# A change to a kernel

A Trainium2 kernel in raw Bass. Each change is traced through the code before it is run; then its result is given, and at the end why.

## The inputs

From the reference program:

~~~python
D_MODEL = 2048
BATCH = 1
SEQ = 256
DEPTH = 1
HEAD_DIM = 128
N_MIX_HEADS = D_MODEL // HEAD_DIM
A_HEADS = N_MIX_HEADS // 4
B_HEADS = (N_MIX_HEADS - A_HEADS) // 2
C_HEADS = N_MIX_HEADS - A_HEADS - B_HEADS
A_DK = HEAD_DIM
A_DV = HEAD_DIM
A_W = A_HEADS * A_DK
B_W = B_HEADS * HEAD_DIM
C_W = C_HEADS * HEAD_DIM
MIX_W = A_W + B_W + C_W
IN_SPLITS = [A_W, A_W, A_W, A_W, B_W, B_W, B_W, B_HEADS, C_W, C_W, C_W]
IN_COLS = sum(IN_SPLITS)
A_CHUNK = 64
B_Q_BLOCK = 128
C_BLOCK = 256
C_TOPK = 3
C_Q_BLOCK = 64
D_FF = 5632
CONV_W = 3
PLE_DIM = 256
EPS = 1e-6
TINY = 1e-30
NEG = -1e30
MIX_WIDTH = D_MODEL
BLOCK = 128
SWA_HEADS = 16
SWA_KV_HEADS = 2
SWA_HEAD_DIM = 64
SWA_GROUP = SWA_HEADS // SWA_KV_HEADS
WINDOW = 128
REL_BUCKETS = 32
REL_MAX_DIST = 128
MLA_HEADS = 8
MLA_Q_RANK = 384
MLA_KV_RANK = 128
MLA_NOPE_DIM = 128
MLA_ROPE_DIM = 64
MLA_V_DIM = 128
MLA_QK_DIM = MLA_NOPE_DIM + MLA_ROPE_DIM
ROPE_THETA = 10000.0
D_FF_2 = 4 * D_MODEL
OFF_SWA_Q = 0
def setup_inputs(seed=0):
    out = dict(first_inputs(seed))
    for name, value in second_inputs(seed + 1).items():
        if name != "x":
            out[name + "_2"] = value
    return out
def setup_inputs(seed=0):
    import zlib
    import numpy as np
    out = dict(_drawn_inputs(seed))
    spreads = {}
    factors = {'attn_norm': 3.946,
     'fox_bf': 4.395,
     'hgrn_onorm': 8.0,
     'fox_qnorm': 8.0,
     'fox_knorm': 8.0,
     'moba_qnorm': 8.0,
     'moba_knorm': 8.0,
     'ffn_norm': 4.233,
     'conv_b': 8.0,
     'ple_norm': 64.0,
     'b_mod_2': 5.096,
     'attn_norm_g_2': 8.0,
     'swa_sinks_2': 200.0,
     'rel_bias_2': 12.301,
     'mla_q_norm_g_2': 31.587,
     'mla_kv_norm_g_2': 38.469,
     'mlp_norm_g_2': 22.836,
     'final_norm_g_2': 21.845}
    for name, (base, spread) in spreads.items():
        noise = np.random.default_rng([zlib.crc32(name.encode()), seed]).standard_normal(out[name].shape)
        drawn = base * np.exp(spread * noise) if base else spread * noise
        out[name] = __import__('jax').numpy.asarray(drawn.astype(out[name].dtype))
    for name, factor in factors.items():
        out[name] = (out[name] * factor).astype(out[name].dtype)
    return out
~~~

## The kernel

This version passes the check below. Parts that the changes do not touch are left out, as marked.

~~~python
from contextlib import ExitStack
import numpy as np
import concourse.bass as bass
from concourse import mybir
F32 = mybir.dt.float32
F32R = mybir.dt.float32r
ACT = mybir.ActivationFunctionType
ALU = mybir.AluOpType
AX = mybir.AxisListType
P = 128
T = 256
DM = 2048
KB = DM // P
# ... lines 14 to 27 left out
CH = 8
# ... lines 29 to 43 left out
NMOD = 2 * 6 * KB
# ... lines 45 to 47 left out
for _name, _k in (("attn", 16), ("ffn", 16), ("ple", 16), ("attn2", 16), ("mlp2", 16),
                  ("fq", 1), ("fk", 1), ("mq", 1), ("mk", 1), ("onorm", 1), ("lb", 4),
                  ("qn", 3), ("kvn", 1), ("bf", 1), ("sink", 16), ("eps", 1), ("bmod", 96), ("conv", 4 * (D_FF // P))):
# ... lines 51 to 62 left out
        before = dict(self.n)
# ... lines 64 to 85 left out
def build(nc, a):
    ctx = ExitStack()
    with ctx:
# ... lines 89 to 121 left out
        modp = at("modp", [P, NMOD], 186.25)
# ... lines 123 to 173 left out
        hs2 = [at("hs2a", [P, CH, 2, T], 128, F32R), at("hs2b", [P, CH, 2, T], 64, F32R)]
# ... lines 175 to 188 left out
        tap_col = lambda n, j, i: par[:, COLS["conv"][0] + 4 * (CH * n + j) + i:COLS["conv"][0] + 4 * (CH * n + j) + i + 1]
# ... lines 190 to 196 left out
        s_modu, s_mod = sem("mod_used"), sem("mod_ready")
# ... lines 198 to 232 left out
        s_xT, s_xtok, s_xa, s_last = map(sem, ("x_transposed", "x_by_token", "x_summed", "first_tokens_done"))
# ... lines 234 to 261 left out
            if kind == "full":
                return [(0, [(t, 8 * h + t) for t in range(8)], h == 0, h == 1)]
            if kind == "eight":
                return [(h, [(t, t) for t in range(8)], True, True)]
            if kind == "quad":
                return [(2 * h + b, [(4 * b + k, k) for k in range(4)], True, True) for b in range(2)]
            raise ValueError(kind)
        NBLK = {"full": 1, "eight": 2, "quad": 4}
        XPAIR = [xs[:, k, :, :] for k in range(KB)]
        XFFN = XPAIR[0:8] + [xc[:, k, :, :] for k in range(8)]
        XP = [px[:, k, :, :] for k in range(2)]
        XD = [xd[:, k, :, :] for k in range(KB)]
        XOF = {"attn": XPAIR, "ffn": XFFN, "ple": XPAIR, "attn2": XD, "mlp2": XD}
        SPLIT_COLS = {U_A + U_B - 1: (32, 64), FIRST["in2"][0] + U_IN2 - 1: (64, P)}
        XLAT = [xlat[:, k, :, :] for k in range(4)]
        XMIX = {"out": [xm[:, k, :, :] for k in range(KB // 2)] + XPAIR[8:16], "out2": XPAIR[8:16] + XPAIR[0:8]}
        SCALED = {"B": 3 * A_H, "C": 3 * A_H + 2 * B_H + 1}
        SCALED["out"] = SCALED["C"] + 2 * C_H
        SCALED["pleg"] = SCALED["out"] + 2 * (D_FF // P)
        SCALED["in2"] = SCALED["pleg"] + U_PLEG
        SCALED["ffn2"] = SCALED["in2"] + U_IN2
        hpairs = lambda buf, n=CH: [buf[:, j, :, :] for j in range(n)]
        EARLY_SUMS = 2
        FIRST_BLOCKS, ENTRY_SUMS = 4, {5: (0, 1), 6: (2,), 7: (3,)}
        MOD_UNIT = 5
        JOB_LAG = 3
        LEVELS = LVL + [128]
        FOX_V, FOX_J, MOBA_N = 7, 13, 2 * U_C - 9
        MIX_AT = 29
        HN_BANK = (4, 5, 7, 6)
        MOBA_J = 1
        REL_AT, VT_AT, LAT, SWA_EARLY = 24, 8, 21, 8
        MLA_J = 2
        SQ_EIGHT, SQ_QUAD, SQ_PLE = 5, 3, 10
        SUMS = lambda n: n + 3 if n else 0
        summed_to = lambda n, i=0: sqs[:, n % 2, :] if n else sqs[:, i, :]
        MERGES = lambda n: 3 * (n - 1) if n else 0
# ... lines 299 to 306 stand in the diff
        SWA_STEP = [9, 10, 12, 13, 15, 16, 18, 19, 24, 25, 27, 28, 30, 31, 33, 34, 35, 36, 37]
        swa_steps = lambda i: [s for s, at_half in enumerate(SWA_STEP) if at_half == i]
        mla_steps = lambda i: share(MLA_H + JOB_LAG, i, MLA_J, 2 * U_OUT - 1)
        out_taken = lambda steps, i: [j - JOB_LAG for j in steps(i) if j >= JOB_LAG]
        qt = lambda t: slice(t * P, (t + 1) * P)
        into = lambda j: strip[:, 2 * B_H - 1 - j:2 * B_H - 1 - j + P]
        spread = lambda j: pick[:, j:j + 1].to_broadcast([P, P])
        low_rows = lambda n: slice(32, 32 + n)
        acc_cols = lambda t, first, n: acc[t][first // 1024][:, first % 1024:first % 1024 + n]
        part = lambda t: slice(P * t, P * (2 * t + 1))
        keys = lambda t: P * (t + 1)
        TOK = {}
        for first, n, tile in ((8, A_H, vtok), (U_A + 2 * B_H, B_H, vfox), (U_A + U_B + 2 * C_H, C_H, vmoba)):
            for k in range(4):
                TOK[first + k] = (tile, 0, 512, k, 4)
            for k in range(n - 4):
                TOK[first + 4 + k] = (tile, 512, T, k, 2)
        TOK_BANKS = {512: 2, T: 1}
        assert all(n in (4, 6) for n in (A_H, B_H, C_H))
        def fox_job(h):
            return dict(scores=lambda t: [(sec[:, S0 + h, qt(t)], sec[:, S0 + B_H + h, 0:keys(t)]),
                                          (spread(h), fkey[:, 0:keys(t)])],
                        bias=causal, scale=1.0, slope=None, sink=None, row=lambda t: fqt[:, B_H * t + h:B_H * t + h + 1],
                        v=[vfox[:, q, h * P:(h + 1) * P] for q in range(2)], rows=slice(0, P), out=mix[:, A_H + h, :])
        def moba_job(h):
            return dict(scores=lambda t: [(sec[:, S1 + h, qt(t)], sec[:, S1 + C_H + h, 0:keys(t)])],
                        bias=dist, scale=None, slope=SLOPES[h], sink=None,
                        v=[vmoba[:, q, h * P:(h + 1) * P] for q in range(2)], rows=slice(0, P), out=mix[:, A_H + B_H + h, :])
        SWA_V, SWA_K, SWA_Q, CQ, CKV, KR = 0, (1, U_IN2), (2, 3, 4, 5, 10, 11, 12, 13), 6, 9, 14
        KR_HALF, KEY_ROWS = (KR, U_IN2), (slice(0, MLA_R), slice(MLA_R, P))
        QN, QR, KN, VN = 0, 8, 12, 20
        LATENT_BANKS = [2 if key else 1 for key in KEY_HALVES]
        FIRST_KEY = KEY_HALVES.index(1)
        _dst = [iter([lat[:, o + q:o + q + 2, :].rearrange("p a t -> p (a t)") for o, n in parts for q in range(0, n, 2)])
                for parts in (((QR, 4), (QN, 8)), ((VN, 8), (KN, 8)))]
        assert 168 == 148 + VN
# ... lines 343 to 402 left out
        def _(pool):
# ... lines 404 to 411 left out
            with pool.Fori(0, POOL_MODS // MOD_SLOTS - 1) as i:
                for n in range(MOD_SLOTS):
                    pool.wait_ge(s_modu, i * MOD_SLOTS + n + 1)
# ... lines 415 to 417 left out
            def mod_loads(m0, m1):
                for m in range(m0, m1):
                    pool.wait_ge(s_modu, m - MOD_SLOTS + 1)
# ... lines 421 to 436 left out
            mod_loads(POOL_MODS + 2 * MOD_SLOTS, NMOD)
# ... lines 438 to 445 left out
        def _(pe):
# ... lines 447 to 480 left out
            def unit(kind, src, xwait=None, between=None, joined=False, split=False, paired=False):
                if paired:
# ... lines 483 to 485 left out
                for half in range(2):
# ... lines 487 to 489 left out
                    pe.wait_ge(s_split if joined or split else s_round, c.val("h", hh + 1))
                    hi, lo = wh[:, hh % HS, :], wl[:, hh % HS, :]
                    for bi, tiles, first, last in gemm_blocks(kind, half):
# ... lines 493 to 495 left out
                        for n, (t, k) in enumerate(tiles):
# ... lines 497 to 501 left out
                            if split:
                                N = xh.shape[-1]
                                if joined:
# ... lines 505 to 508 left out
                            elif joined:
# ... lines 510 to 515 left out
                        if not joined and not split:
# ... lines 517 to 523 left out
            def token_unit(u, between):
                tile, at_col, width, e, of = TOK[u]
                ks = 1024 // width
                for half in range(2):
# ... lines 528 to 533 left out
                    for n in range(ks):
                        k = ks * (2 * e + half) + n
                        xh, xl = XPAIR[k][:, 0, :], XPAIR[k][:, 1, :]
# ... lines 537 to 637 left out
            def first_blocks():
                for h in range(2 * FIRST_BLOCKS):
# ... lines 640 to 646 left out
                    for g in range(2):
                        low = []
                        for k in range(4 * g, 4 * g + 4):
                            pair = XPAIR[8 * q + k]
# ... lines 651 to 667 left out
                        for k in low:
                            m = nc.tensor.matmul(PS[t][:, 0:T], lo[:, k * P:(k + 1) * P], XPAIR[k][:, 0, :], start=False, stop=False)
# ... lines 670 to 674 left out
            def projection(u, between):
                if u in TOK:
                    token_unit(u, between)
                else:
                    unit("full", XPAIR, between=between, split=u in SPLIT_COLS)
# ... lines 680 to 703 left out
            def eights(name, src, between):
                for u in range(U_OUT):
                    unit("eight", src[0:8], XS[name] if u == 0 else None, lambda q: between(2 * u + q))
                for u in range(U_OUT):
                    unit("eight", src[8:16], XS[name] + 8 if u == 0 else None, paired=0 < u < U_OUT - 2)
# ... lines 709 to 737 left out
            def x_by_token(i):
# ... lines 739 to 754 left out
            def ups(src, n=CH, name=None, late_sums=None, joined=False, paired=True, between=None):
                for j in range(n):
                    unit("full", src, XS[name] if name and j == 0 else None, joined=joined, paired=paired,
                         between=between and (lambda q: between(2 * j + q)))
                    if j == 1 and late_sums is not None:
                        square_sums(late_sums)
            ups(XFFN, name="ffn", late_sums=N_FFN, paired=False)
            ups(XFFN)
            for _ in range(NC1 - 1):
                ups(XFFN)
                down(hs)
                ups(XFFN)
            ups(XFFN, CH_LAST)
            down(hs)
            ups(XFFN, CH_LAST, paired=False, between=sums_back)
# ... lines 770 to 788 left out
            for u in range(KB // 4):
                unit("quad", hpairs(hs, CH_LAST), joined=True)
# ... lines 791 to 794 left out
            for u in range(U_PLEG):
                unit("full", XPAIR, XS["ple"] if u == 0 else None, lambda q: pleg(2 * u + q),
                     paired=u > 1 and u != REL_AT // 2)
# ... lines 798 to 824 left out
            for u in range(U_IN2):
                unit("full", XD, XS["attn2"] if u == 0 else None, lambda q: swa(2 * u + q), True, u == KR)
# ... lines 827 to 840 left out
                            m = nc.tensor.matmul(PS[4][:, k * T:(k + 1) * T], perm[:, o:o + P], ROPE[0], start=True, stop=True)
                        m.then_inc(s_pm, 1)
                    else:
                        nc.tensor.matmul(PS[4 + r % 2][:, 0:T], perm[:, 0:P], ROPE[r], start=True, stop=True).then_inc(s_pm, 1)
                if n == FIRST_KEY:
                    pe.wait_ge(s_cl, 4)
                hh, b, nb = c.n["h"], c.n["b"], LATENT_BANKS[n]
                pe.wait_ge(s_split, hh + 1)
                src = XLAT[3:4] if KEY_HALVES[n] else XLAT[0:3]
                for q in range(nb):
                    pe.wait_ge(s_evac, b + q - 3)
                    if n in VALUE_HALF:
                        out, xh, xl = PS[(b + q) % 4], src[0][:, 0, qt(q)], src[0][:, 1, qt(q)]
                        hi, lo = wh[:, hh % HS, 0:512], wl[:, hh % HS, 0:512]
                        nc.tensor.matmul(out[:, :], xh, hi, start=True, stop=False)
                        nc.tensor.matmul(out[:, :], xh, lo, start=False, stop=False)
                        m = nc.tensor.matmul(out[:, :], xl, hi, start=False, stop=True)
                        continue
                    for r in range(2):
                        out = PS[(b + q) % 4][:, r * T:(r + 1) * T]
                        for k, pair in enumerate(src):
                            t = (2 * q + r) * len(src) + k
                            hi, lo = wh[:, hh % HS, t * P:(t + 1) * P], wl[:, hh % HS, t * P:(t + 1) * P]
                            nc.tensor.matmul(out, hi, pair[:, 0, :], start=k == 0, stop=False)
                            nc.tensor.matmul(out, hi, pair[:, 1, :], start=False, stop=False)
                            m = nc.tensor.matmul(out, lo, pair[:, 0, :], start=False, stop=k == len(src) - 1)
                m.then_inc(s_used, 1)
                c.n["h"] += 1
                c.n["b"] += nb
            def mla(i):
                if i == MLA_J:
                    pe.wait_ge(s_evac, FIRST["out2"][1])
                for j in mla_steps(i):
                    if j == 0:
                        pe.wait_ge(s_kvr, len(ROPE))
                    job_step(J_MLA, mla_job, MLA_H, j)
# ... lines 877 to 884 stand in the diff
            down(hs2[0])
            down(hs2[1], last=True)
            assert c.n["h"] == 2 * UNITS and c.n["b"] == FIRST["end"][1]
        @block.scalar
        def _(act):
            c, SCALED_OF = Counts(act, h=0, b=0, t=0, g=0, y=0, k=0, a=0, u=0), []
            def rnd(h):
                if h < 2 * UNITS:
                    u = h // 2
                    if h == 0:
                        act.wait_ge(s_w0, 16)
                    elif h == 2:
                        act.wait_ge(s_w2, 16)
                    elif h in (1, 3):
                        act.wait_ge(s_raw[u], 16)
                    elif h % 2 == 0:
                        v = 16 * (u // RAW + 1)
                        act.wait_ge(s_raw[u % RAW], v + c.i * (c.per["h"] * 16 // (2 * RAW)) if c.per else v)
                    if h >= HS:
                        act.wait_ge(s_used, c.val("h", h - HS + 1))
                    nc.scalar.activation(wh[:, h % HS, :], raw[:, u % RAW, (h % 2) * 1024:(h % 2 + 1) * 1024],
                                         ACT.Copy).then_inc(s_round, 1)
            def step(after=None, between=None, first=None, late=None):
                for q in range(2):
                    if first and q == 0:
                        first()
                    rnd(c.n["h"] + LOOK)
                    c.n["h"] += 1
                    if after and q == 0:
                        after()
                    if late and q == 1:
                        late()
                    if between:
                        between(q)
            def half_copy(tmps):
                u = c.n["u"]
# ... lines 921 to 971 left out
            def hi_normed(ks):
                for k in ks:
                    act.wait_ge(s_yn, k + 1)
                    nc.scalar.activation(xs[:, k, 0, :], yn[:, k % 4, :], ACT.Identity, bias=SH2[:, k:k + 1]
                                         ).then_inc(s_yh, 1)
# ... lines 977 to 1153 left out
            def h_hi(buf, j):
                c.n["y"] += 1
                act.wait_ge(s_hy, c.val("y", c.n["y"]))
                nc.scalar.activation(buf[:, j, 0, :], yf[:, (c.n["y"] - 1) % 2, :], ACT.Copy).then_inc(s_hh, 1)
            def gates(n=CH, first=None, after=None, rooted=None):
                for j in range(n):
# ... lines 1160 to 1163 left out
                    elif rooted is not None and j == 2:
                        step(first=low_half, after=lambda: (root(rooted), tap(0, 2, 0)),
                             late=lambda: (tap(1, 1, 1), gelu(0), gelu(1)))
                    else:
                        step(first=low_half, after=lambda: tap(j - 1), late=lambda: gelu(j - 1))
            def ups(buf, n=CH, after=None, late=None, last=None):
                for j in range(n):
                    step(first=low_half if j or after else None, after=(lambda: h_hi(buf, j - 1)) if j else after,
                         late=last if last and j == n - 2 else None if j else late)
# ... lines 1173 to 1176 left out
            def downs(after, late):
                step(first=low_half, after=after, late=late)
# ... lines 1179 to 1181 left out
            ups(hs, after=lambda: tap(CH - 1), late=lambda: gelu(CH - 1))
            for _ in range(NC1 - 1):
                c.n["k"] += 1
                gates(first=low_half, after=lambda: h_hi(hs, CH - 1))
                downs(lambda: tap(CH - 1), lambda: gelu(CH - 1))
                ups(hs)
            c.n["k"] += 1
            gates(CH_LAST, low_half, lambda: h_hi(hs, CH - 1))
            downs(lambda: tap(CH_LAST - 1), lambda: gelu(CH_LAST - 1))
            ups(hs, CH_LAST, last=hi_p)
# ... lines 1192 to 1198 left out
            for n in range(2 * U_PLEP):
# ... lines 1200 to 1202 left out
                if n == 0:
                    h_hi(hs, CH_LAST - 1)
# ... lines 1205 to 1259 left out
                    act.wait_ge(s_qk, 2 + k // 3)
                    nc.scalar.activation(XLAT[k][:, 0, :], sec2[:, CQ + k, :], ACT.Copy).then_inc(s_ch, 1)
                for j in swa_steps(i):
                    job_step(J_SWA, swa_job, SWA_H, j)
                    k, r = divmod(j - JOB_LAG, 2)
                    if r and k >= 0:
                        act.wait_ge(s_oe, J_SWA + 2 * k + 2)
                        his("in2", XMIX["out2"][k:], [mix[:, k, :]])
                if i == LAT:
                    root_table()
                if i == LAT - 1:
                    act.wait_ge(s_evac, FIRST["in2"][1] + CKV + 1)
                    nc.scalar.activation(hsq4[:, :, :], sec2[:, CQ:CQ + 4, :], ACT.Square).then_inc(s_hsq, 1)
            for u in range(U_IN2):
                step((lambda: squares(N_ATTN2, 3), root_table, lambda: root(N_ATTN2))[u] if u < 3 else lambda: in2_bias(u - 1),
                     lambda q: swa(2 * u + q), late=(lambda: (in2_bias(0), in2_bias(1))) if u == 2 else None)
            for n in range(len(LATENT_BANKS)):
                rnd(c.n["h"] + LOOK)
                if n == 0:
                    in2_bias(U_IN2 - 1)
                else:
                    latent_take(n - 1)
                swa(2 * U_IN2 + n)
                c.n["h"] += 1
            latent_take(len(LATENT_BANKS) - 1)
            def mla(i):
                for j in mla_steps(i):
                    job_step(J_MLA, mla_job, MLA_H, j)
                for h in out_taken(mla_steps, i):
                    act.wait_ge(s_oe, J_MLA + h + 1)
                    his("out2", XMIX["out2"][8 + h:], [mix[:, 8 + h, :]])
            eights("out2", J_END, mla, N_MLP2, "mlp2", "mix2", lambda: shift_hi(1, SH2))
            def ups2(buf, first=None):
                for j in range(CH):
                    step((lambda: h_hi(buf, j - 1)) if j else first)
            def downs2(first, between=None):
                for u in range(KB // 2):
# ... lines 1297 to 1312 stand in the diff
                    act.wait_ge(s_xT, i + 1)
                    nc.scalar.activation(xt[:, t, 512 * g:512 * (g + 1)], PS[4 + i % 4][:, :], ACT.Copy).then_inc(s_xtok, 1)
            def token_squares(g, t):
                act.wait_ge(s_xa, 8 * (NC2 - 1) + 2 * g + t + 1)
                if g:
                    act.wait_ge(s_lsq, 2 * g + t - 1)
                nc.scalar.activation(sqt[:, t, :], xt[:, t, 512 * g:512 * (g + 1)], ACT.Square,
                                     accum_out=ssq[:, 4 * t + g:4 * t + g + 1]).then_inc(s_lsq, 1)
            def final(i):
                g, r = divmod(i - 5, 4)
                if g >= 0 and r < 2:
# ... lines 1324 to 1331 stand in the diff
            for t in range(2):
                token_squares(3, t)
                act.wait_ge(s_lsq, 7 + t)
                act.wait_ge(s_pre, 1)
                nc.scalar.activation(rcol[:, t:t + 1], ssq[:, 4 * t + 3:4 * t + 4], ACT.Sqrt, scale=1.0 / DM, bias=pre[:, t:t + 1]
                                     ).then_inc(s_rms, 1)
                act.wait_ge(s_rcol, t + 1)
                for q in range(2):
                    b = y[:, t, 512 * q:512 * (q + 1)]
                    nc.scalar.activation(b, b, ACT.Copy, scale=rcol[:, t:t + 1]).then_inc(s_fina, 1)
        @block.vector
        def _(dve):
            c = Counts(dve, h=0, b=0, c=0, m=0, g=0, y=0, l=0, t=0, k=0, a=0)
            def link(*ins):
                for i in ins:
                    i.then_inc(s_dch, 1)
                c.n["c"] += len(ins)
                dve.wait_ge(s_dch, c.val("c", c.n["c"]))
            def sub(h):
                if h < 2 * UNITS:
                    dve.wait_ge(s_round, c.val("h", h + 1))
                    if h // 2 in SPLIT_COLS:
                        o, e = SPLIT_COLS[h // 2]
                        high = wh[:, h % HS, :].rearrange("p (k c) -> p k c", c=P)[:, :, o:e]
                        full = raw[:, (h // 2) % RAW, (h % 2) * 1024:(h % 2 + 1) * 1024].rearrange("p (k c) -> p k c", c=P)
                        nc.vector.tensor_tensor(high, full[:, :, o:e], high.bitcast(F32), ALU.subtract).then_inc(s_split, 1)
                        return
                    nc.vector.tensor_tensor(wl[:, h % HS, :], raw[:, (h // 2) % RAW, (h % 2) * 1024:(h % 2 + 1) * 1024],
                                            wh[:, h % HS, :].bitcast(F32), ALU.subtract).then_inc(s_split, 1)
            def half(before=None, after=None, pre=None):
                if pre:
                    pre()
                if before:
                    dve.wait_ge(s_used, c.val("h", c.n["h"]))
                    before()
                sub(c.n["h"] + LOOK)
# ... lines 1368 to 1438 left out
            def mods(n):
                for j in range(n):
                    m = c.n["m"]
                    dve.wait_ge(s_modl[m % 2], 16 * (m // 2 + 1))
                    nc.vector.tensor_tensor_reduce(out=modraw[:, m % 2, :], in0=modraw[:, m % 2, :],
                                                   in1=cb[:, (m % 2) * 1024:(m % 2 + 1) * 1024],
                                                   scale=1.0, scalar=0.0, op0=ALU.mult, op1=ALU.add,
                                                   accum_out=modp[:, m:m + 1]).then_inc(s_modu, 1)
                    c.n["m"] += 1
            def fulls(n, ev, nmod=lambda j: 0, between=lambda i: None, late=0, jobs=lambda i: None, behind=False):
                for j in range(n):
                    if behind and j > late:
                        half(lambda: (ev(j - 1), jobs(2 * j)), after=lambda: between(2 * j))
                    else:
                        half((lambda: ev(j - 1)) if j > late else None, after=lambda: between(2 * j), pre=lambda: jobs(2 * j))
                    half((lambda: [ev(k) for k in range(late)]) if late and j == late else None,
                         after=lambda: (between(2 * j + 1), mods(nmod(j))), pre=lambda: jobs(2 * j + 1))
# ... lines 1456 to 1516 left out
            def normed_lo(ks):
                for k in ks:
                    lo(XS["mlp2n"] + k, XPAIR[k], yn[:, k % 4, :], SH2[:, k:k + 1])
# ... lines 1520 to 1716 left out
            fulls(U_A, keep_first, between=lambda i: (entry(i), hgrn(i)), late=3)
# ... lines 1718 to 1766 left out
            def gate_in(j):
                q = j % 2
                if c.n["g"] >= 2:
                    dve.wait_ge(s_conv, c.val("g", c.n["g"] - 1))
                take_scaled(hg[:, q, 2:T + 2], tk, rstd)
            def conv(j):
                q, g = j % 2, c.n["g"]
                w = lambda i: tap_col(c.n["k"], j, i)
                dve.wait_ge(s_tap, c.val("g", g + 1))
                link(nc.vector.scalar_tensor_tensor(cv[:, q, :], hg[:, q, 1:T + 1], w(1), cv[:, q, :], ALU.mult, ALU.add))
                nc.vector.scalar_tensor_tensor(cv[:, q, :], hg[:, q, 0:T], w(0), cv[:, q, :], ALU.mult, ALU.add).then_inc(s_conv, 1)
                c.n["g"] += 1
# ... lines 1779 to 1789 left out
            def h_lo(buf, j):
                l = c.n["l"]
                dve.wait_ge(s_hh, c.val("l", l + 1))
                nc.vector.tensor_tensor(buf[:, j, 1, :], yf[:, l % 2, :], buf[:, j, 0, :].bitcast(F32),
                                        ALU.subtract).then_inc(s_h, 1)
                c.n["l"] += 1
            def gates(n, first=None, lo_first=None, mod=lambda j: mods(1), rooted=None):
                def late():
                    rms_ready(rooted)
                    dve.wait_ge(s_used, c.n["h"])
                    for j in range(2):
                        gate_in(j)
                        conv(j)
                for j in range(n):
                    if rooted is not None and j in (1, 2):
                        half(after=late if j == 2 else None)
                    else:
                        half((lambda: gate_in(j - 1)) if j else first, after=(lambda: conv(j - 1)) if j else lo_first)
                    half(after=lambda: mod(j))
            def units(n, ev, first=None, lo_first=None, h_lo_of=None, mod=None, last=None, each=lambda i: None):
                for j in range(n):
                    half((lambda: ev(j - 1)) if j else first,
                         after=lambda: (h_lo_of(j - 1) if j and h_lo_of else lo_first() if lo_first and j == 0 else None,
                                        last() if last and j == n - 1 else None, each(2 * j)))
                    half(after=lambda: (mod(j) if mod else None, each(2 * j + 1)))
            def downs(first, lo_first=None, gate=None, mod=None, each=None):
                for i in range(KB):
                    half((lambda: add_blocks([i - 1], gate)) if i else first,
                         after=lo_first if i == 0 else (lambda: each(i)) if each else
                         ((lambda: mod(i // 2)) if mod and i % 2 else None))
            def lo_p():
                for k in range(2):
                    dve.wait_ge(s_yh, XS["p"] + k + 1)
                    nc.vector.tensor_tensor(XP[k][:, 1, :], pin[:, k, :], XP[k][:, 0, :].bitcast(F32), ALU.subtract
                                            ).then_inc(s_xs, 1)
            def last_down(gate=None):
                return lambda: add_blocks([KB - 1], gate)
            def sum_take(chunk, g, t):
                dst = acc_cols(t, 512 * g, 512)
                if chunk:
                    m = nc.vector.tensor_tensor(dst, bank()[:, :], dst, ALU.add)
                else:
                    m = nc.vector.tensor_copy(dst, bank()[:, :])
                m.then_inc(s_evac, 1)
            def token_downs(chunk, first, lo_first, mod):
                for i in range(2 * CH):
                    g, r = divmod(i, 4)
                    half((lambda: sum_take(chunk, g - 1, r)) if g and r < 2 else None if i else first,
                         after=lo_first if i == 0 else (lambda: mod(i // 2)) if i % 2 else None)
            def last_sums(chunk):
                return lambda: [sum_take(chunk, 3, t) for t in range(2)]
            def sums_to_x(m):
                dve.wait_ge(s_accT, m + 1)
                b = x[:, 2 * m:2 * m + 2, :].rearrange("p a t -> p (a t)")
                nc.vector.tensor_tensor(b, PS[4 + m % 4][:, :], b, ALU.add).then_inc(s_accx, 1)
            def next_taps():
                c.n["k"] += 1
            link(nc.vector.memset(hg[:, :, 0:2], 0.0))
            one_mod = lambda j: mods(1)
            gates(CH, rooted=N_FFN)
            units(CH, product, first=lambda: gate_in(CH - 1), lo_first=lambda: conv(CH - 1), h_lo_of=lambda j: h_lo(hs, j),
                  mod=one_mod)
# ... lines 1852 to 1858 stand in the diff
            units(CH_LAST, product, first=last_sums(NC1 - 1), h_lo_of=lambda j: h_lo(hs, j), mod=one_mod, last=lo_p,
                  each=sums_to_x)
            for n in range(2 * U_PLEP):
                half(None if n else (lambda: product(CH_LAST - 1)), after=(lambda: mods(1)) if n else (lambda: h_lo(hs, CH_LAST - 1)))
                c.n["b"] += 2
            dve.wait_ge(s_evac, FIRST["down1"][1])
            dve.wait_ge(s_accx, KB // 2)
            def summed(i):
                lo_x("ple", (2 * i - 2, 2 * i - 1))
                early_adds(N_PLE, i, SQ_QUAD + 1, 2)
            for i in range(KB // 2):
                half((lambda: add_joined((2 * i - 2, 2 * i - 1))) if i else None, after=(lambda: summed(i)) if i else None)
            tail(lambda: add_joined((KB - 2, KB - 1)))
            lo_x("ple", (KB - 2, KB - 1))
            square_adds(N_PLE, 2)
            def ple_in(j):
                take_scaled(yf[:, j % 2, :], tk, rstd)
            def ple_add(j):
                dve.wait_ge(s_ps, j + 1)
                link(nc.vector.tensor_tensor(up[:, j % 2, :], yf[:, j % 2, :], mix[:, j, :], ALU.mult))
                nc.vector.tensor_tensor(x[:, j, :], x[:, j, :], up[:, j % 2, :], ALU.add).then_inc(s_pled, 1)
            def mod_parts(n0, n1, done=None):
                part = modp[:, 2 * n0 * KB:2 * n1 * KB].rearrange("p (n a) -> p n a", a=2)
                m = mod[:, n0 * KB:n1 * KB]
                link(nc.vector.tensor_tensor(m, part[:, :, 0], part[:, :, 1], ALU.add))
                i = nc.vector.tensor_tensor(m, m, cols("bmod")[:, n0 * KB:n1 * KB], ALU.add)
                if done is None:
                    link(i)
                else:
                    i.then_inc(done, 1)
            def gained(n, scale, weight):
                g = gmod[:, n * KB:(n + 1) * KB]
                link(nc.vector.tensor_scalar(g, scale, 1.0, None, ALU.add))
                nc.vector.tensor_tensor(g, g, weight, ALU.mult).then_inc(s_mod, 1)
                dve.wait_ge(s_mod, n + 1)
            rest = NMOD - LATE_MODS - c.n["m"]
            assert rest >= 0 and NMOD - LATE_MODS >= 10 * KB
            def ple_first(j):
                mods(len(share(rest, j, 0, U_PLEG)))
                if j == 0:
                    square_adds(N_PLE, 3)
                if j == 1:
                    dve.wait_ge(s_modu, 4 * KB)
                    mod_parts(0, 2)
                    gained(0, SC1, cols("attn2"))
                if j == 5:
                    dve.wait_ge(s_modu, 10 * KB)
# ... lines 1906 to 1924 left out
            def swa(i):
# ... lines 1926 to 1953 left out
                if i in (2, 3):
                    mods(1)
# ... lines 1956 to 1960 left out
            fulls(U_IN2, lambda j: take_rstd("in2", j, rstd_b), between=swa, late=2, jobs=swa_jobs, behind=True)
# ... lines 1962 to 1980 left out
                            nc.vector.tensor_tensor(sec2[rows, k, :], rtmp[rows, 0, :], rtmp[rows, 1, :], ALU.add)
                        nc.vector.memset(sec2[KEY_ROWS[1], KR, :], 0.0).then_inc(s_kvr, 1)
            for n in range(len(LATENT_BANKS)):
                half(lambda: (latent_take(n - 1) if n else None, swa_jobs(2 * U_IN2 + n)),
                     after=lambda: (swa(2 * U_IN2 + n), rope(n - ROPE_AT)))
                c.n["b"] += LATENT_BANKS[n]
            tail(lambda: latent_take(len(LATENT_BANKS) - 1))
            def mla_jobs(i):
                for j in mla_steps(i):
                    if j == 0:
                        dve.wait_ge(s_kvr, len(ROPE))
                    job_step(J_MLA, mla_job, MLA_H, j)
            def mla(i):
                mods(i % 2)
                for h in out_taken(mla_steps, i - 1):
                    lo(XS["mix2"] + 8 + h, XMIX["out2"][8 + h], mix[:, 8 + h, :])
            dve.wait_ge(s_evac, FIRST["out2"][1])
            eights("out2", J_END, mla, mla_jobs, N_MLP2, "mlp2", G1, lambda: shift_lo(1, SH2))
            def relu2(j):
                y = c.n["y"]
                dve.wait_ge(s_hy, c.val("y", y - 1))
                take(up[:, j % 2, :])
                dve.wait_ge(s_evac, c.val("b", c.n["b"]))
                dve.wait_ge(s_h, c.val("y", y - 1))
                nc.vector.scalar_tensor_tensor(yf[:, y % 2, :], up[:, j % 2, :], 0.0, up[:, j % 2, :],
                                               ALU.max, ALU.mult).then_inc(s_hy, 1)
                c.n["y"] += 1
            def relu_in(n):
                take_rstd("ffn2", n, rstd)
                c.n["y"] += 1
            def first_half(n):
                if n == 2:
                    link(nc.vector.memset(rstd[:, T:T + 2], 1.0))
                    rms_ready(N_MLP2)
                if n == 3:
                    h_lo(hs2[0], 0)
# ... lines 2017 to 2033 stand in the diff
                    dve.wait_ge(s_xtok, n + 1)
                if n == 0:
                    dve.wait_ge(s_g2r, 16)
                nc.vector.tensor_tensor(gated[:, n % 2, :], bank()[:, :], g2row[:, cols_g], ALU.mult).then_inc(s_evac, 1)
                dve.wait_ge(s_evac, c.n["b"])
                nc.vector.tensor_tensor(xt[:, t, cols_g], xt[:, t, cols_g], gated[:, n % 2, :], ALU.add).then_inc(s_xa, 1)
            def weighted(g, t):
                n, cols_g = 8 * (NC2 - 1) + 2 * g + t, slice(512 * g, 512 * (g + 1))
                if n == 8 * (NC2 - 1):
                    dve.wait_ge(s_finr, 16)
                dve.wait_ge(s_xa, n + 1)
                nc.vector.tensor_tensor(y[:, t, cols_g], xt[:, t, cols_g], finrow[:, cols_g], ALU.mult).then_inc(s_yx, 1)
            def last_sums(chunk):
                return lambda: [sum_step(chunk, 3, t) for t in range(2)]
            def downs2(chunk, first, lo_first=None, each=lambda i: None):
                for i in range(2 * CH):
                    g, r = divmod(i, 4)
                    half((lambda: sum_step(chunk, g - 1, r)) if g and r < 2 else None if i else first,
                         after=lambda: (lo_first() if i == 0 and lo_first else None, each(i)))
            def final(i):
                g, r = divmod(i, 4)
                if g and r < 2:
                    weighted(g - 1, r)
                if i == 2 * CH - 1:
                    dve.wait_ge(s_lsq, 6)
# ... lines 2059 to 2065 stand in the diff
            downs2(NC2 - 1, last_sums(NC2 - 2), each=final)
            for t in range(2):
                if t == 0:
                    dve.wait_ge(s_last, 1)
                else:
                    dve.wait_ge(s_used, 2 * UNITS)
                sum_step(NC2 - 1, 3, t)
                weighted(3, t)
                dve.wait_ge(s_rms, N_FINAL + t + 1)
                nc.vector.reciprocal(rcol[:, t:t + 1], rcol[:, t:t + 1]).then_inc(s_rcol, 1)
                dve.wait_ge(s_rcol, t + 1)
                for q in range(2, 4):
                    b = y[:, t, 512 * q:512 * (q + 1)]
                    nc.vector.tensor_scalar(b, b, rcol[:, t:t + 1], None, ALU.mult).then_inc(s_find, 1)
_OUT = "out_0_dram"
def kernel(**inputs):
    import concourse.bacc as bacc
    from concourse.bass_utils import run_bass_kernel_spmd as run
    i = {k: np.asarray(v) for k, v in inputs.items()}
    f32 = np.float32
    def feature_major(m):
        return np.ascontiguousarray(m.T.reshape(-1, P, m.shape[0]).transpose(1, 0, 2))
    def tiles(m):
        k, n = m.shape
        return m.reshape(k // P, P, n // P, P).transpose(2, 1, 0, 3)
    w = np.zeros((UNITS, P, 2, 8, P), f32)
    at = [0]
    def put(t, per_half):
        b, _, k, _ = t.shape
        if per_half == 0:
            w[at[0]:at[0] + b] = t.reshape(b, P, 2, 8, P)
            at[0] += b
        else:
            t = t.reshape(b // (2 * per_half), 2, per_half, P, k, P).transpose(0, 3, 1, 2, 4, 5)
            n = t.shape[0]
            w[at[0]:at[0] + n, :, :, 0:per_half * k] = t.reshape(n, P, 2, per_half * k, P)
# ... lines 2102 to 2104 left out
        for first, nb in ((0, 4), (4, t.shape[2] - 4)):
# ... lines 2106 to 2112 left out
        for first in range(0, t.shape[2], 4):
# ... lines 2114 to 2159 left out
    first = at[0] - U_UQ - U_UKV
# ... lines 2161 to 2187 left out
    par[:, COLS["conv"][0]:] = taps.transpose(2, 1, 0).reshape(P, -1)
# ... lines 2189 to 2211 left out
    arrays = {
        "w": w.reshape(UNITS, P, 2048),
        "wmod": np.ascontiguousarray(i["w_mod_2"][0].T).reshape(6 * KB, P, 2, 1024).transpose(0, 2, 1, 3).reshape(NMOD, P, 1024),
# ... lines 2215 to 2229 left out
~~~

## The check

Each version is built for the chip and then run in the instruction-level simulator with its race detector on. The run must end, and the outputs must be finite and agree with the reference within bounds. A version can fail by a data race, a semaphore race, a deadlock, NaN or inf, wrong values, a read of memory that it has not written, or a refusal by the build. The simulator fills memory that was never written with NaN and refuses most reads of bytes that still belong to an earlier tile. The race detector takes semaphore waits and drains, with what follows from them, as order. Queue order serves between TensorE's matmuls and transposes, except in the row-tile case below; on another engine it does not order a compute instruction's write after an earlier compute instruction's read, whatever the distance. It also counts as data races, when nothing orders them, two engines on one PSUM bank and 32-partition quadrant, reads included; two matmuls from different row tiles of one tiling mode into one bank and quadrant; and two Pool instructions in which different Q7 cores both read or both write the same 16 partitions, the cores being counted from each operand's start partition. A wait on an engine's compute instruction covers its earlier compute instructions. Most reads of SBUF or PSUM bytes last written under another tensor's name are refused, padding included.

## Change 1, to the kernel above

~~~diff
--- before.py
+++ after.py
@@ -299,8 +299,8 @@
         def share(n, i, first, end):
             i, m = i - first, end - first
             return range(n * i // m, n * (i + 1) // m) if 0 <= i < m else ()
-        normed_in = lambda u: share(KB, u, 3, 14)
-        LATE_MODS = 18
+        normed_in = lambda u: share(KB, u, 2, CH)
+        LATE_MODS = 10
         POOL_MODS = NMOD - LATE_MODS
         fox_steps = lambda i: share(B_H + JOB_LAG, i, FOX_J, MOBA_N)
         moba_steps = lambda i: share(C_H + JOB_LAG, i, MOBA_J, 2 * U_OUT - 1)
@@ -877,8 +877,8 @@
             eights("mix2", XMIX["out2"], mla)
             pe.wait_ge(s_sh, 4)
             ups(XD, name="mlp2", late_sums=N_MLP2, joined=True, paired=False)
-            ups(XD, joined=True, paired=False)
             pe.wait_ge(s_xs, XS["mlp2n"] + KB)
+            ups(XPAIR)
             for n in range(NC2 - 2):
                 down(hs2[n % 2], x_by_token if n == 0 else lambda i: None)
                 ups(XPAIR)
@@ -1297,16 +1297,14 @@
                     step(None if u else first, between=between and (lambda q: between(2 * u + q)))
             def relu2(n):
                 y, u = c.n["y"], up[:, n % 2, :]
-                if n == CH:
-                    act.wait_ge(s_modu, NMOD)
                 add_bias("ffn2", n, u, ACT.Relu)
                 act.wait_ge(s_evac, FIRST["ffn2"][1] + n + 1)
                 act.wait_ge(s_h, y - 1)
                 nc.scalar.activation(yf[:, y % 2, :], u, ACT.Square).then_inc(s_hy, 1)
-                h_hi(hs2[n // CH], n % CH)
-            for n in range(2 * CH):
+                h_hi(hs2[0], n)
+            for n in range(CH):
                 step((lambda: root(N_MLP2)) if n == 2 else (lambda: relu2(n - 1)) if n > 2 else None,
-                     late=(lambda: (relu2(0), relu2(1))) if n == 2 else lambda: hi_normed(normed_in(n)))
+                     late=lambda: (relu2(0) if n == 2 else None, relu2(1) if n == 2 else None, hi_normed(normed_in(n))))
             def x_by_token(i):
                 if i < 8:
                     g, t = divmod(i, 2)
@@ -1324,8 +1322,10 @@
                     token_squares(g, r)
                 if i == 2 * CH - 1:
                     root_table()
+            act.wait_ge(s_modu, NMOD)
+            ups2(hs2[1], lambda: relu2(CH - 1))
             for n in range(NC2 - 2):
-                downs2((lambda: h_hi(hs2[(n + 1) % 2], CH - 1)) if n else lambda: relu2(2 * CH - 1), x_by_token if n == 0 else None)
+                downs2(lambda: h_hi(hs2[(n + 1) % 2], CH - 1), x_by_token if n == 0 else None)
                 ups2(hs2[n % 2])
             downs2(lambda: h_hi(hs2[1], CH - 1))
             downs2(None, final)
@@ -1852,7 +1852,7 @@
             for chunk in range(NC1 - 1):
                 gates(CH, first=lambda: product(CH - 1), lo_first=lambda: (h_lo(hs, CH - 1), next_taps()),
                       mod=lambda j: mods(1 + (j == 4)))
-                token_downs(chunk, lambda: gate_in(CH - 1), lambda: conv(CH - 1), lambda j: mods(1 + (j == 4)))
+                token_downs(chunk, lambda: gate_in(CH - 1), lambda: conv(CH - 1), lambda j: mods(1 + (j in (2, 4, 6))))
                 units(CH, product, first=last_sums(chunk), h_lo_of=lambda j: h_lo(hs, j), mod=lambda j: mods(1 + (j in (1, 5))))
             gates(CH_LAST, first=lambda: product(CH - 1), lo_first=lambda: (h_lo(hs, CH - 1), next_taps()))
             token_downs(NC1 - 1, lambda: gate_in(CH_LAST - 1), lambda: conv(CH_LAST - 1), one_mod)
@@ -2017,17 +2017,16 @@
                     h_lo(hs2[0], 1)
                 normed(normed_in(n))
             def second_half(n):
-                if n < CH:
-                    mods(1)
-                if n == CH:
+                if n == 1:
                     dve.wait_ge(s_modu, NMOD)
                     mod_parts(5, 6, s_g2)
                 if n >= 3:
-                    h_lo(hs2[(n - 1) // CH], (n - 1) % CH)
-                normed_lo(normed_in(n - 1))
-            for n in range(2 * CH):
+                    h_lo(hs2[0], n - 1)
+                normed_lo(normed_in(n))
+            for n in range(CH):
                 half((lambda: relu_in(n - 1)) if n > 2 else None, after=lambda: first_half(n))
                 half((lambda: (relu_in(0), relu_in(1))) if n == 2 else None, after=lambda: second_half(n))
+            units(CH, relu2, first=lambda: relu_in(CH - 1), lo_first=lambda: h_lo(hs2[0], CH - 1), h_lo_of=lambda j: h_lo(hs2[1], j))
             def sum_step(chunk, g, t):
                 n, cols_g = 8 * chunk + 2 * g + t, slice(512 * g, 512 * (g + 1))
                 if chunk == 0:
@@ -2059,7 +2058,7 @@
                     link(nc.vector.tensor_reduce(pre, ssq.rearrange("p (t g) -> p t g", g=4)[:, :, 0:3], AX.X, ALU.add))
                     nc.vector.tensor_scalar(pre, pre, 1.0 / DM, col("eps"), ALU.mult, ALU.add).then_inc(s_pre, 1)
             for n in range(NC2 - 2):
-                downs2(n, (lambda: relu2(CH - 1)) if n else lambda: relu_in(2 * CH - 1),
+                downs2(n, lambda: relu2(CH - 1),
                        lo_first=lambda: h_lo(hs2[(n + 1) % 2], CH - 1))
                 units(CH, relu2, first=last_sums(n), h_lo_of=lambda j: h_lo(hs2[n % 2], j))
             downs2(NC2 - 2, lambda: relu2(CH - 1), lo_first=lambda: h_lo(hs2[1], CH - 1))
~~~

### Trace

1. Hunks in order.
 (a) `normed_in` becomes `share(KB, u, 2, CH)`, and `LATE_MODS` goes from 18 to 10, so `POOL_MODS` goes from 174 to 182. Touches yn, xs, s_yn, s_yh, s_xs, s_modu, s_modl.
 (b) PE: the second eight ffn2 units read XPAIR unjoined and paired. The `s_xs` wait moves ahead of them.
 (c) ACT: the joined loop has 8 trips, and `hi_normed` also runs at n == 2.
 (d) ACT: `act.wait_ge(s_modu, NMOD)`, then `ups2(hs2[1], ...)`. The first `downs2` begins with `h_hi`.
 (e) DVE: `token_downs` takes two more mods per chunk.
 (f) DVE: `second_half` drops its mods, does `mod_parts(5, 6, s_g2)` at n == 1, takes lo parts in the same unit, runs 8 trips, then `units(CH, relu2, ...)`.
 (g) DVE: `downs2` in the loop always begins with `relu2(CH - 1)`.

2. Shares. With i = u-2 and m = 6 the ranges are u=2: 0-1; 3: 2-4; 4: 5-7; 5: 8-9; 6: 10-12; 7: 13-15. All 16 appear, and u = 0, 1 give `()`. At most three are in flight in the four `yn[:, k % 4, :]` slots.

3. Mod count. NMOD = 192. Late consumers are `swa` at i in (2, 3), giving 2, and `mla` with `mods(i % 2)`. The old total of 18 less 8 (`second_half`) less 2 leaves 8 for `mla`. The new total of 2 + 8 = 10 agrees with `LATE_MODS`.
 The other 182 must come before. 5632/128 = 44 tiles, with full chunks of 8 and `CH_LAST` = 4 (quad), so NC1 = 5 and the loop runs 4 chunks. The odd i of `token_downs` gives j = 0..7: formerly 9 mods, now 11, so +8 in all. `rest = NMOD - LATE_MODS - c.n["m"]` is therefore unchanged, and 182 >= 160 satisfies the assertion.

4. Pool. `modraw[:, m % 2, :]` gives two slots, and 182/2 = 91 is whole, so the loop makes 90 trips. Its last wait is s_modu >= 89*2+1+1 = 180, and the DVE reaches that count before the late mods. The split at `POOL_MODS + 2 * MOD_SLOTS` is still late mod 4, taken by the same `mla` step as before. Lines 421-436 are left out, but the position of the late mods relative to them has not moved.

5. `mod_parts(5, 6)` reads modp columns 160-191. `dve.wait_ge(s_modu, NMOD)` stands directly before it, and all 192 mods have been issued by the end of `mla`, so the wait can be met and orders the accumulator outputs. The consumer of s_g2 and the address of g2row are left out; the request now comes up to seven units earlier. No printed line shows a conflict.

6. Can ACT and DVE block each other at n = 2? DVE half 4: sub, `rms_ready`, `normed` 0-1. Half 5: `relu_in(0), relu_in(1)`, sub, then `normed_lo` 0-1, which needs the hi parts from ACT. ACT step 2: root; second half: rnd, `relu2(0)`, `relu2(1)`, `hi_normed` 0-1. Let Y be the y count at entry. `relu2(0)` and `relu2(1)` ask s_h >= Y-1 and Y, all from earlier phases, and their inputs come before the DVE's blocking point. No cycle here.

7. n = 3. ACT `relu2(2)` needs s_h >= Y+1. DVE half 6 does `relu_in(2)`, then `h_lo(hs2[0], 0)` and 1 in `first_half`, whose s_hh came from step 2. `normed` 2-4 follows, ACT takes the hi parts in its second half, and DVE half 7 does `h_lo(2)` and lo 2-4.
 At n = 7: `h_lo(6)` and lo 13-15. Half 15 has no `before`, so nothing there waits for PE unit 8.

8. Is a yn slot rewritten too early? k = 4 (slot 0) is written in half 6, while lo 0 was in half 5. The body of `normed` is left out. In the old schedule k = 6 (unit 7, half 14) followed lo 2 (unit 6, second half 13), which is the same spacing of one half. The same holds now at 13-15 after 10-12. So whatever wait serves the old spacing must already be strong enough for this one; the unseen body bears no judgement beyond that.

9. xs overwrite. `XMIX["out2"]` places PE reads of XPAIR in the out2 phase. `hi_normed` at step 2 comes after `root(N_MLP2)`, which follows PE's `square_sums` at j == 1 of the ffn2 units, after out2 on PE. The Trainium skill's TensorE page says matmuls start and complete in program order, so those reads are over. The first chunk reads XD, not XPAIR.

10. PE gate. `pe.wait_ge(s_xs, XS["mlp2n"] + KB)` needs all 16 lo parts, issued by half 15. ACT `hi_normed` in step 7 follows rnd(15+LOOK), which needs only halves the PE has finished, provided LOOK <= HS, as the look-ahead already requires. The gate opens before the first XPAIR matmul. Paired units: `units` has a `before` only on even halves, so the DVE's `before` waits there never ask for an odd s_used inside a pair.

11. Hand-over of relu from ACT to DVE. ACT step 8: `relu2(7)` as `first`. DVE half 0: `relu_in(7)`, sub, `h_lo(hs2[0], 7)`. That waits on s_hh, which ACT gives after its s_hy increment Y+8.
 Then DVE `relu2(0)`: y = Y+8; s_hy >= Y+7 means the ACT's read of up slot 0 by `relu2(6)` is over; s_h >= Y+7 frees yf slot Y%2. Its own increment is Y+9, strictly after ACT's Y+8 through s_hh. So two engines incrementing s_hy, or s_evac, are ordered and no wait is met by the wrong one.
 `relu2(1)` waits s_hy >= Y+8, covering the read of up slot 1 by `relu2(7)`.

12. Middle and last trips: unit j does `relu2(j-1)`, ACT `h_hi(hs2[1], j-1)`, DVE `h_lo(hs2[1], j-1)`. Index 7 falls to `downs2`: ACT `h_hi(hs2[1], 7)` for n = 0, DVE `relu2(7)` and `h_lo(hs2[1], 7)`. Nothing is skipped or doubled; 16 y counts in all.

13. The removed ACT wait guarded hs2[1]. It returns as `act.wait_ge(s_modu, NMOD)` before `ups2`, ahead of the first `h_hi(hs2[1], 0)`. The DVE's own wait is at n == 1. hs2[1] was first written around unit 9 before, and still is.

14. Values. XPAIR holds gain, rstd and shift (`bias=SH2`), so `relu2` on DVE needs neither bias nor rstd, and `max(up,0)*up` is the square of the relu. Block counts stay one per full unit, so the end assertion on `c.n["b"]` holds.

15. Weighing: no fault found. The riskiest new access is PE reading XPAIR eight units earlier, closed by the moved `pe.wait_ge(s_xs, XS["mlp2n"] + KB)` with lo parts finished in half 15. What remains open is the earlier g2row request and the unseen `normed` waits. The forecast is a pass.

Verdict before the run: it passes the check (chance of passing: 83 in 100).

### Result

The version passed the check. It also gave the right result on a Trainium2 chip.

## Why change 1 passed

A near version deadlocked:

~~~text
DeadlockException: Deadlock detected!
simulate(): machine quiescent with 43 timeline(s) still parked — deadlock:
  core 0 I-10713: parked on SemWait { wait: SyncWait { sync_type: semaphore, id: 105, ant_name: Some("lo_ready"), wait_mode: sem_ge_imm, wait_value: Some(520), wait_reg: None }, receive_overhead_ns: 29 }
  core 0 I-107
~~~

From that version to this one:

~~~diff
--- before.py
+++ after.py
@@ -1305,5 +1305,5 @@
             for n in range(CH):
                 step((lambda: root(N_MLP2)) if n == 2 else (lambda: relu2(n - 1)) if n > 2 else None,
-                     late=(lambda: (relu2(0), relu2(1))) if n == 2 else lambda: hi_normed(normed_in(n)))
+                     late=lambda: (relu2(0) if n == 2 else None, relu2(1) if n == 2 else None, hi_normed(normed_in(n))))
             def x_by_token(i):
                 if i < 8:
~~~

The fragile place is the first normalised blocks. With `normed_in = lambda u: share(KB, u, 2, CH)`, unit 2 owns blocks 0 and 1, so the Scalar engine must write their high parts in the trip that also runs `relu2(0)` and `relu2(1)`. The line `hi_normed(normed_in(n))` at the end of the `late` lambda does so for every n.

In the near version the n == 2 branch ran only the two `relu2` calls, and blocks 0 and 1 got no high part. The Vector engine's `normed_lo(normed_in(n))` for them comes in its second half of unit 2; by the pattern of `lo_p` it likely waits on `s_yh` (the body of `lo` is left out). The Scalar engine cannot catch up: `relu2(2)` in its next trip needs `relu_in(2)`, which the Vector engine issues only in its following half. Each waits for the other. No further `sub` posts low halves, which fits I-10713 parked on `lo_ready` at 520, likely the TensorE wait on `s_split`.

The deciding rule comes from the code: each low part needs its high part first. Elsewhere, `pe.wait_ge(s_xs, XS["mlp2n"] + KB)` holds back the XPAIR reads, and all sixteen low parts are issued by half 15.

The trace in hindsight. The forecast was right. Steps 2 and 6 decided it: unit 2 owns blocks 0-1, and step 6 orders `hi_normed` 0-1 after `relu2(1)` and sees no cycle; the near version lacks exactly that call.

Step 15 is false in "PE reading XPAIR eight units earlier": the wait moved up eight units, but the first such ffn2 read formerly came after eight XD units and a `down` of `KB // 2` = 8 units as well, so it is sixteen earlier. Its choice of riskiest access also passes over the n == 2 call.

Step 8 leans on the left-out body of `normed`, step 5 on the unseen use of `s_g2`, and step 4 on an unprinted `MOD_SLOTS`. The pass settles these doubts for the checker; the chip run gave the right result.

To carry over. When a schedule table such as `normed_in` is shifted to start at an earlier trip, check that every engine's special branch for that trip still makes the call the table now assigns to it.
